# A change to a kernel

A Trainium2 kernel in raw Bass. Each change is traced through the code before it is run; then its result is given, and at the end why.

## The inputs

From the reference program:

~~~python
D_MODEL = 1024
BATCH = 1
SEQ = 512
DEPTH = 1
D_MIX = D_MODEL
ATTN_HEAD_DIM = 64
ATTN_HEADS = (D_MIX // 2) // ATTN_HEAD_DIM
ATTN_KV_HEADS = 2
ATTN_WIDTH = ATTN_HEADS * ATTN_HEAD_DIM
ATTN_KV_WIDTH = ATTN_KV_HEADS * ATTN_HEAD_DIM
WINDOW = 128
BLOCK = 128
ROPE_THETA = 10000.0
GLA_HEADS = 4
GLA_WIDTH = D_MIX - ATTN_WIDTH
GLA_DV = GLA_WIDTH // GLA_HEADS
GLA_DK = GLA_DV // 2
GLA_QK_WIDTH = GLA_HEADS * GLA_DK
GLA_GATE_RANK = 16
GLA_GATE_TAU = 16.0
GLA_CHUNK = 64
D_FF = 2816
PLE_DIM = 256
EPS = 1e-6
IN_SIZES = (ATTN_WIDTH, ATTN_KV_WIDTH, ATTN_KV_WIDTH,
            GLA_QK_WIDTH, GLA_QK_WIDTH, GLA_WIDTH, GLA_GATE_RANK, GLA_WIDTH)
D_IN = sum(IN_SIZES)
DEPTH_2 = 2
CHUNK = 64
Q_BLOCK = 128
ROPE_THETA_2 = 500000.0
ROPE_FRACTION = 4
NORM_EPS = 1e-6
N_MIXERS = 2
DIFF_HEAD_DIM = 64
DIFF_HEADS = D_MODEL // (2 * DIFF_HEAD_DIM)
DIFF_V_DIM = 2 * DIFF_HEAD_DIM
DSA_HEAD_DIM = 64
DSA_HEADS = D_MODEL // DSA_HEAD_DIM
DSA_Q_RANK = D_MODEL // 4
def setup_inputs(seed=0):
    out = dict(first_inputs(seed))
    for name, value in second_inputs(seed + 1).items():
        if name != "x":
            out[name + "_2"] = value
    return out
def setup_inputs(seed=0):
    import zlib
    import numpy as np
    out = dict(_drawn_inputs(seed))
    spreads = {}
    factors = {'q_norm': 7.131,
     'k_norm': 6.378,
     'attn_sinks': 7.237,
     'gla_b_gate': 2.745,
     'ple_gate_norm': 4.716,
     'norm_mix_2': 2.681,
     'norm_mlp_2': 2.733,
     'diff_q_norm_2': 5.074,
     'diff_k_norm_2': 5.011,
     'diff_lam_k1_2': 6.801,
     'diff_subln_2': 4.07,
     'dsa_cq_norm_2': 7.723,
     'dsa_q_norm_2': 8.0,
     'dsa_k_norm_2': 8.0}
    for name, (base, spread) in spreads.items():
        noise = np.random.default_rng([zlib.crc32(name.encode()), seed]).standard_normal(out[name].shape)
        drawn = base * np.exp(spread * noise) if base else spread * noise
        out[name] = __import__('jax').numpy.asarray(drawn.astype(out[name].dtype))
    for name, factor in factors.items():
        out[name] = (out[name] * factor).astype(out[name].dtype)
    return out
~~~

## The kernel

This version passes the check below. Parts that the changes do not touch are left out, as marked.

~~~python
from contextlib import ExitStack
import math
import numpy as np
import concourse.bass as bass
from concourse import mybir
F32 = mybir.dt.float32
F32R = mybir.dt.float32r
BF16 = mybir.dt.bfloat16
I32 = mybir.dt.int32
U8 = mybir.dt.uint8
ALU = mybir.AluOpType
ACT = mybir.ActivationFunctionType
AX = mybir.AxisListType
P = 128
D = 1024
S = 512
KT = D // P
NT = S // P
BC = 256
EPS = 1e-6
BIG = 1e30
HD = 64
# ... lines 23 to 31 left out
PAIR_UNITS = [(g, n) for g in range(KT) for n in (3, 1, 2, 0)]
MASK_UNITS = [(g, n) for n in range(1, NT) for g in range(KT)]
G_FFN1, G_MIX, G_FFN2, G_PLEG, G_PLE, G_MIX0, G_MLP0, G_MIX1, G_MLP1 = range(0, 72, 8)
G_QN, G_KN, G_GLA, G_DQ, G_DK, G_SUB, G_SQ, G_SK, G_CQ, G_BG, G_LQ, G_LK, G_SINK = (
    72, 73, 74, 75, 76, 77, 78, 79, 80, 82, 84, 85, 86)
G_ROWS = 87
NORM_GAIN = [G_FFN1, G_MIX, G_FFN2, G_PLEG, G_MIX0, G_MLP0, G_MIX1, G_MLP1]
def constants():
    c = {}
    p = np.arange(P)
    c["c_ident"] = np.eye(P, dtype=np.float32)
    sel = np.zeros((P, 3, 46), np.float32)
    sel[p, 0, 14 + p // HD] = 1 / HD
    sel[:, 1, 14:16] = 1 / P
# ... lines 46 to 52 stand in the diff
        for i in range(32):
            rot[h0 + 32 + i, h0 + i] = -1
            rot[h0 + i, h0 + 32 + i] = 1
    c["c_rot"] = rot
    d = p % HD
    inv1 = np.power(np.float32(10000.0), -(2 * (d % 32)).astype(np.float32) / np.float32(64))
    inv2 = np.power(np.float32(500000.0), -(2 * (d // 4 % 8)).astype(np.float32) / np.float32(16))
    c["c_inv"] = np.stack([inv1, inv2], 1).astype(np.float32)
    c["c_pos"] = np.arange(S, dtype=np.float32)[None]
    qi, kj = p[:, None], np.arange(2 * P)[None]
    rel = kj - P - qi
    band = np.where((rel <= 0) & (rel > -P), 0, -BIG).astype(np.float32)
    first = np.where(kj < P, -BIG, band).astype(np.float32)
    chunk = np.where((qi < 64) & (np.arange(P)[None] >= 64), -BIG, 0).astype(np.float32)
    c["c_mask"] = np.concatenate([first, band, chunk], 1)
# ... lines 68 to 70 left out
    c["c_level"] = np.stack(lev, 1).astype(np.float32).reshape(P, -1)
    half = np.zeros((P, 2, P), np.float32)
# ... lines 73 to 96 left out
def program(nc, io, out):
# ... lines 98 to 100 left out
    with ctx:
# ... lines 102 to 116 left out
        def alias(name, shape, dt, offset):
            return nc.alloc_sbuf_tensor_at(name, shape, dt, offset=region_at + offset)
        xg_hi = alias("xg_hi", [P, KT, S], F32R, 0)
        xg_lo = alias("xg_lo", [P, KT, S], F32R, KB)
        h_hi = alias("h_hi", [P, KT, S], F32R, 2 * KB)
        h_lo = alias("h_lo", [P, KT, S], F32R, 3 * KB)
        free_x = alias("free_x", [P, 2 * KT, S], F32, 0)
        free_h = alias("free_h", [P, 2 * KT, S], F32, 2 * KB)
        xg2_hi, xg2_lo, h2_hi, h2_lo, free_x2, free_h2 = h_hi, h_lo, xg_hi, xg_lo, free_h, free_x
        level = alias("level", [P, 8, P], U8, 2 * KB + 14 * S * 4)
        wgu = alias("wgu", [16, 256], F32, 2 * KB + 15 * S * 4)
        rstd = alias("rstd", [P, S], F32, 4 * KB)
        rstd_tok = sb("rstd_tok", [P, NT])
        buf_a = sb("buf_a", [P, 2, S])
        buf_b = sb("buf_b", [P, 2, S])
        buf_c = sb("buf_c", [P, 2, S])
        buf_d_at = nc.sbuf_base() if callable(nc.sbuf_base) else nc.sbuf_base
        buf_d = sb("buf_d", [P, 2, S])
# ... lines 135 to 142 stand in the diff
        arena_at = nc.sbuf_base() if callable(nc.sbuf_base) else nc.sbuf_base
        arena = sb("arena", [P, 10752])
        p_hi = nc.alloc_sbuf_tensor_at("p_hi", [P, 2, S], F32R, offset=arena_at + 9728 * 4)
        p_lo = nc.alloc_sbuf_tensor_at("p_lo", [P, 2, S], F32R, offset=arena_at)
        kmask = nc.alloc_sbuf_tensor_at("kmask", [P, NT - 1, 2 * S], BF16, offset=arena_at + 8192 * 4)
        gains = sb("gains", [P, G_ROWS])
        gcol = sb("gcol", [P, 8])
        ident = sb("ident", [P, P])
        ident_bf = sb("ident_bf", [P, P], BF16)
        sel = sb("sel", [P, 3, 46])
        spread = sb("spread", [P, KT * P], F32R)
        rot = sb("rot", [P, P])
        inv = sb("inv", [P, 2])
        mask_bf = sb("mask_bf", [P, 5 * P], BF16)
# ... lines 157 to 167 left out
        def use(name, kind, v=0):
            if name in ("a2", "a3"):
                per = {"_oc": KT, "_hi": 0}.get(kind, KT * NT)
                return sem("pairs" + kind), v + (per if name == "a3" else 0)
            users = {"_hi": ("gla", "sub", "cq"), "_rot": ("gq",), "_sin": ("gq",), "_cos": ("gq",),
                     "_out": ("gq", "gla", "sub", "cq")}.get(kind, tuple(TILES))
            each = {"_rms": lambda n: 1, "_rs": lambda n: 1, "_sq": lambda n: (TILES[n] + 1) // 2,
                    "_msq": lambda n: (TILES[n] + 1) // 2}.get(kind, TILES.get)
            return sem("norm" + kind), v + sum(each(n) for n in users[:users.index(name)])
# ... lines 177 to 185 left out
        def load(e, c, j, src, nk=KT, cols=BC):
            if c >= 2 or not isinstance(j, int):
                e.wait_ge(sem("lo_done"), 2 * j + (c - 1))
            dst = w_raw[:, c % 2, :].rearrange("p (k f) -> p k f", f=BC)[:, 0:nk, 0:cols]
            e.dma_start(dst, src).then_inc(sem(f"landed{c % 2}"), 16)
# ... lines 191 to 202 left out
        def lo(e, c, j=0):
# ... lines 204 to 207 left out
            e.tensor_tensor(w_lo[:, c % 2, 0:n], w_raw[:, c % 2, 0:n], w_hi[:, c % 2, 0:n].bitcast(F32),
                            ALU.subtract).then_inc(sem("lo_done"), 1)
# ... lines 210 to 224 left out
        glr = ssq[0:16, :]
# ... lines 226 to 236 left out
        p0 = [b[:, :, :] for b in (buf_c, buf_d)]
# ... lines 238 to 248 left out
        gkx, qx1, qx2, qx3 = buf_d[:, :, :], free_h[:, 4:6, :], free_h[:, 6:8, 256:512], free_h[:, 6:8, 0:128]
# ... lines 250 to 270 left out
        GN = {
# ... lines 272 to 305 left out
        def _(sp):
            tok = io["x"].rearrange("a (n p) d -> p (a n) d", p=P)
            xin = arena[:, 0:4096].rearrange("p (n d) -> p n d", n=NT)
            stack = buf_d[:, 0, 0:P]
# ... lines 310 to 327 left out
            for g, name in ((G_QN, "q_norm"), (G_KN, "k_norm"), (G_DQ, "diff_q_norm_2"), (G_DK, "diff_k_norm_2"),
                            (G_SQ, "dsa_q_norm_2"), (G_SK, "dsa_k_norm_2")):
                for half in range(2):
                    n_rows += 1
                    sp.dma_start(stack[g:g + 1, HD * half:HD * half + HD], io[name]).then_inc(sem("gain_rows"), 16)
            for g, names in ((G_LQ, ("diff_lam_q1_2", "diff_lam_q2_2")), (G_LK, ("diff_lam_k1_2", "diff_lam_k2_2"))):
                for half in range(2):
                    n_rows += 1
                    sp.dma_start(stack[g:g + 1, HD * half:HD * half + HD], io[names[half]]).then_inc(sem("gain_rows"), 16)
# ... lines 337 to 386 left out
            sp.dma_start(kswap[0:HD, :], kk[HD:P, :]).then_inc(sem("kswap"), 16)
            sp.dma_start(kswap[HD:P, :], kk[0:HD, :]).then_inc(sem("kswap"), 16)
# ... lines 389 to 400 left out
            def gather(r, name, z, i):
# ... lines 402 to 407 left out
                for h in range(2):
                    sp.dma_start(buf_a[HD * h:HD * h + HD, r % 2, :],
                                 z[HD * h:HD * h + 16, 4 * i:4 * i + 4, :]).then_inc(packed(r)[0], 16)
            def scatter(r, z, i):
                sp.wait_ge(sem("rope_sum"), r + 1)
                for h in range(2):
                    sp.dma_start(z[HD * h:HD * h + 16, 4 * i:4 * i + 4, :],
                                 buf_b[HD * h:HD * h + HD, r % 2, :]).then_inc(turned_back(r)[0], 16)
# ... lines 416 to 446 left out
            for h in range(2):
                sp.dma_start(buf_a[HD * h:HD * h + HD, 0, :], qi[HD * h:HD * h + 16, 0:4, :]).then_inc(packed(PACK["qi"])[0], 16)
            sp.wait_ge(*use("kx", "_nrm", 1))
            sp.dma_start(buf_a[0:HD:4, 1, :], ki[0:16, :]).then_inc(packed(PACK["kx"])[0], 16)
            sp.dma_start(ki[HD + 16:P, :], ki[16:HD, :]).then_inc(sem("kswap"), 16)
# ... lines 452 to 454 left out
            for h in range(2):
                sp.dma_start(ki[HD * h:HD * h + 16, :], buf_b[0:HD:4, 1, :]).then_inc(turned_back(PACK["kx"])[0], 16)
# ... lines 457 to 482 left out
        def _(pe):
            def mm(out, lhsT, rhs, start=True, stop=True):
                return pe.matmul(out, lhsT, rhs, start=start, stop=stop)
            def mm3(out, w, a, first, last):
                mm(out, w[0], a[0], first, False)
                mm(out, w[0], a[1], False, False)
                return mm(out, w[1], a[0], False, last)
# ... lines 490 to 507 left out
            def tok_part(c, m, width, per_bank, after=None, a=(xg_hi, xg_lo), mid=None):
                for t in range(NT):
                    dst = two(c, m + t // per_bank)[:, (t % per_bank) * width:(t % per_bank + 1) * width]
                    ts = slice(t * P, (t + 1) * P)
                    for k in range(KT):
                        last = mm3(dst, (a[0][:, k, ts], a[1][:, k, ts]), wtile(c, k, m, width), k == 0, k == KT - 1)
# ... lines 514 to 524 left out
            def stats(p):
                pe.wait_ge(sem("ssq_done"), 7 * (p + 1))
                last = mm(bank[4], mean[:], ssq[:])
                if p in (1, 4, 6):
                    for t in range(NT):
                        last = mm(bank[5][:, t:t + 1], ssq[:, t * P:(t + 1) * P], mean[:, 0:1])
                last.then_inc(sem("ms"), 1)
            hcount = [0]
            def ffn(name, groups, p, gated, between=None, before_down=None):
                for g, tiles in enumerate(groups):
                    c, nb = at[name, g, "up"], tiles if gated else tiles // 2
                    if g == 0:
                        blk(c, a=xg(p), waits=xg_waits(p))
                        stats(p)
# ... lines 539 to 553 left out
            def gn_stat(name, i):
# ... lines 555 to 558 left out
                for j in range(d["pairs"][i].shape[1]):
                    idx = d["tiles"][2 * i + j][2]
                    first, final = 2 * i + j == 0, 2 * i + j == len(d["tiles"]) - 1
                    for n in range(NT):
                        last = mm(bank[4][32 * n:32 * n + 32, 0:P], sel[:, d["sel"], 14 - 2 * idx:46 - 2 * idx],
                                  squares(name, i)[:, j, n * P:(n + 1) * P], first, final)
                last.then_inc(use(name, "_msq")[0], 1)
            def rotate(i):
                pe.wait_ge(*use("gq", "_nrm", i + 1))
                if i >= 2:
                    pe.wait_ge(*use("gq", "_sin", i - 1))
                mm(bank[4 + i % 2], rot[:], buf_a[:, i % 2, :]).then_inc(use("gq", "_rot")[0], 1)
            def gn_step(name, i, rope=False):
                idx = GN[name]["tiles"][i][2]
                if i == 0:
                    pe.wait_ge(*use(name, "_rs", 1))
                if (name, i) == ("sk", 0):
                    pe.wait_ge(sem("dot_relu"), 24)
                before = use(name, "_nrm", i - 1)
# ... lines 578 to 585 stand in the diff
                pe.wait_ge(*packed(r))
                if r:
                    pe.wait_ge(sem("rope_sin"), r)
                mm(bank[5], rot[:], buf_a[:, r % 2, :]).then_inc(sem("rope_rot"), 1)
            pe.wait_ge(sem("const_a"), 16)
            pe.wait_ge(sem("gain_rows"), 16 * 30)
            pe.transpose(bank[7][:, 0:G_ROWS], buf_d[0:G_ROWS, 0, 0:P], ident[0:G_ROWS, 0:G_ROWS]).then_inc(sem("gains_t"), 1)
            pe.wait_ge(sem("x_in"), 16 * NT)
            for k in range(KT):
                if k >= 3:
                    pe.wait_ge(sem("x_copied"), k - 2)
                for n in range(NT):
                    last = pe.transpose(bank[4 + k % 3][:, n * P:(n + 1) * P],
                                        arena[:, n * D + k * P:n * D + (k + 1) * P], ident[:])
                last.then_inc(sem("x_tr"), 1)
            def setup(g):
# ... lines 602 to 604 left out
                mm(bank[7], mean[0:1, :], arena[0:1, 1024:1536]).then_inc(sem("pos_mm"), 1)
                pe.wait_ge(sem("lam_prod"), 1)
                mm(bank[6][:, 0:1], arena[:, 2048:2176], sm[:, 64:65])
                mm(bank[6][:, 1:2], arena[:, 2176:2304], sm[:, 64:65])
                mm(bank[6][:, 8:16], mean[0:8, :], sm[0:8, 66:74]).then_inc(sem("lam_mm"), 1)
# ... lines 610 to 612 left out
            stats(1)
# ... lines 614 to 625 left out
            for m in range(2):
                mm(bank[6 + m], wgu[:, m * P:(m + 1) * P], glr).then_inc(sem("gate_mm"), 1)
# ... lines 628 to 632 left out
            def a1_scores(u):
# ... lines 634 to 636 left out
                for half in range(2):
                    dst = bank[a1_bank(u) + half]
                    if u % 2 == 0:
                        mm(dst, ident_bf[:], first_mask, True, False)
                    else:
                        mm(dst.rearrange("p (b k) -> p b k", b=2), ident_bf[:],
                           band_mask.unsqueeze(1).to_broadcast([P, 2, 2 * P]), True, False)
                for b in range(2):
                    n = 2 * (u % 2) + b
                    for half in range(2):
                        hs = slice(HD * half, HD * half + HD)
                        keys = ak if half == kv else ak_swap
                        first = P if n == 0 else 0
                        last = mm(bank[a1_bank(u) + half][:, b * 256 + first:(b + 1) * 256],
# ... lines 651 to 661 left out
            def a1_values(u):
# ... lines 663 to 666 left out
                for b in range(2):
                    n = 2 * (u % 2) + b
                    for w in ((1,) if n == 0 else (0, 1)):
                        for half in range(2):
                            last = mm(bank[6 + t % 2][HD * half:HD * half + HD, n * P:(n + 1) * P],
                                      av[:, n - 1 + w, kv * HD:(kv + 1) * HD],
# ... lines 673 to 680 left out
            def gla_diagonal(hp):
                for I in range(NT):
                    for half in range(2):
                        hs, at0 = slice(HD * half, HD * half + HD), slice(I * P, (I + 1) * P)
                        last = mm(bank[2 * hp + half][:, at0], gk[hs, hp, at0], gq[hs, hp, at0])
# ... lines 686 to 696 left out
            def gla_level(l):
                pe.wait_ge(sem("gla_k"), FORMED.index(l) + 1)
                pe.wait_ge(sem("gla_q"), (2, 4, 5, 7, 8, 9, 10)[FORMED.index(l)])
                for hp in range(2):
                    for I in range(NT):
                        for half in range(2):
                            hs, q0 = slice(HD * half, HD * half + HD), (hp * NT + I) * HD
                            last = mm(bank[PAIR[l] + half][:, q0:q0 + HD], kl[l][hs, hp, I * P:(I + 1) * P],
                                      ql[l][hs, q0:q0 + HD])
                last.then_inc(sem("gla_s"), 1)
            def gla_cross(dst, hp, J, dq, qmat, q0, slot):
                for half in range(2):
                    hs, at0 = slice(HD * half, HD * half + HD), (J + dq) * P - q0
                    last = mm(bank[dst + half][:, slot * P:(slot + 1) * P], gkx[hs, hp, J * P:(J + 1) * P],
# ... lines 711 to 749 left out
            for h in range(4):
                for I in range(NT):
                    for J in range(I + 1):
                        a = (acc_at[:, 8 * (h % 2) + 4 * (h // 2) + I, :] if I == J else
                             cross_at[:, 6 * h + (J, 4 + J, 3)[I - J - 1], :])
                        last = mm(bank[4 + h][:, I * P:(I + 1) * P], gv[:, J, h * P:(h + 1) * P], a, J == 0, J == I)
# ... lines 756 to 784 left out
            def embed(g):
# ... lines 786 to 797 left out
                else:
                    pe.wait_ge(sem("emb_ssq"), 7)
                    mm(bank[5], mean[:], emb_sum).then_inc(sem("emb_ms"), 1)
                    pe.wait_ge(sem("pos_f32"), 1)
                    mm(bank[7], mean[0:1, :], pos_row).then_inc(sem("pos_mm"), 1)
            ffn("ffn2", GROUPS1, 2, True, between=embed, before_down=p_transpose)
            blk(at["gate"], waits=xg_waits(3))
            stats(3)
# ... lines 806 to 828 left out
            stats(4)
# ... lines 830 to 839 left out
            def pairs_attention(name, dsa, early=False):
# ... lines 841 to 843 left out
                def scores(u):
# ... lines 845 to 855 left out
                    for cc in range(2):
                        hs = slice(HD * cc, HD * cc + HD)
                        mm(score_bank(u, cc)[:, 0:w], q2[hs, g, n * P:(n + 1) * P], k2[hs, g, 0:w], True, False)
                    for cc in range(2):
                        dst = score_bank(u, cc)
                        if dsa:
                            last = mm(dst[:, 0:w], ident_bf[:], kmask[:, n - 1, 0:w], False, True)
                        else:
                            last = mm(dst[:, n * P:w], ident_bf[:], chunk_mask, False, True)
# ... lines 865 to 884 left out
                def values(u):
# ... lines 886 to 893 left out
                    for J in range(n + 1):
                        for cc in range(2 if dsa else 1):
                            if dsa:
                                dst = bank[6][HD * cc:HD * cc + HD, u % NT * P:(u % NT + 1) * P]
                                v = v2[:, J, (2 * g + cc) * HD:(2 * g + cc + 1) * HD]
                            else:
                                dst, v = bank[6 + g % 2][:, n * P:(n + 1) * P], v2[:, J, g * P:(g + 1) * P]
                            last = mm(dst, v, free_x2[:, 8 + 2 * (u % 2) + cc, J * P:(J + 1) * P], J == 0, J == n)
                    last.then_inc(use(name, "_pv")[0], 1)
                def spread_sums(q):
# ... lines 904 to 908 left out
                    for i in range(8):
                        cc = i % 2
                        last = mm(bank[7][HD * cc:HD * cc + HD, i // 2 * P:(i // 2 + 1) * P],
                                  recip3[:, q % 2, i:i + 1].to_broadcast([P, HD]), ident[:])
# ... lines 913 to 942 left out
            def dots(n, heads):
                for hh in heads:
# ... lines 945 to 951 left out
                    hs = slice(HD * (hh % 2), HD * (hh % 2) + HD)
                    mm(bank[6 + u % 2][:, 0:(n + 1) * P], qi[hs, hh // 2, n * P:(n + 1) * P],
# ... lines 954 to 1002 left out
            def first_scores(h):
# ... lines 1004 to 1009 left out
                for cc in range(2):
                    mm(bank0(h)[:, cc, :].rearrange("p (g k) -> p g k", k=P), ident_bf[:],
                       chunk_mask.unsqueeze(1).to_broadcast([P, 4, P]), True, False)
                for g in range(4):
                    for cc in range(2):
                        hs = slice(HD * cc, HD * cc + HD)
                        last = mm(bank0(h)[:, cc, g * P:(g + 1) * P], q2[hs, 4 * h + g, 0:P], k2[hs, 4 * h + g, 0:P],
                                  False, g == 3)
                last.then_inc(sem("n0_s"), 1)
            def first_transposes(h):
                pe.wait_ge(sem("n0_prob"), h + 1)
                for g in range(4):
                    for cc in range(2):
                        part = slice(g * P, (g + 1) * P)
                        last = pe.transpose(bank0(h)[:, cc, part], p0[h][:, cc, part], ident[:])
                last.then_inc(sem("n0_t"), 1)
            def first_values(h):
                pe.wait_ge(sem("n0_ptc"), h + 1)
                pe.wait_ge(sem("evac"), c + 10 + 2 * h)
                for g in range(4):
                    for cc in range(2):
                        head, part = 2 * (4 * h + g) + cc, slice(g * P, (g + 1) * P)
                        last = mm(bank[6 + h][HD * cc:HD * cc + HD, part], v2[:, 0, head * HD:(head + 1) * HD],
                                  pt0[h][:, cc, part])
                last.then_inc(sem("n0_pv"), 1)
            def in_v(b, i):
# ... lines 1036 to 1045 left out
                if j == 10:
                    pe.wait_ge(*use("sq", "_rms", 1))
                    pe.transpose(bank[4][:, P:2 * P], rs_sq[:], ident[:]).then_inc(sem("rs_t"), 1)
# ... lines 1049 to 1059 left out
            stats(6)
# ... lines 1061 to 1083 left out
        def _(act):
# ... lines 1085 to 1091 left out
            def stats(p):
                act.wait_ge(sem("ms"), p + 1)
                last = a(rstd[:], bank[4], ACT.Sqrt, bias=eps[:])
                if p in (1, 4, 6):
                    last = a(rstd_tok[:], bank[5][:, 0:NT], ACT.Sqrt, bias=eps[:])
                last.then_inc(sem("rms"), 1)
            hcount, scount = [0], [0]
            def ffn(name, groups, p, gated, p_next, between=None, before_down=None):
                stats(p)
                for g, tiles in enumerate(groups):
                    c, h0, s0 = at[name, g, "up"], hcount[0], scount[0]
                    hcount[0] += tiles // 2
                    def gated_pair(j, first=False):
# ... lines 1105 to 1111 left out
                        a(hidden(p)[0][:, bass.ds(2 * j, 2), :], buf_d[:], ACT.Copy).then_inc(sem("h_hi_done"), 1)
                        hi(act, c + 3, j)
                    def square_pair(j, first=False):
                        if first:
                            hi(act, c + 2, j)
                        for s_ in range(2):
                            act.wait_ge(sem("hmul"), 2 * j + (h0 + s_ + 1))
                            a(hidden(p)[0][:, bass.ds(4 * j + 2 * s_, 2), :], buf_d[:], ACT.Copy).then_inc(sem("h_hi_done"), 1)
# ... lines 1120 to 1146 left out
            def gn_rms(name):
                act.wait_ge(*use(name, "_msq", len(GN[name]["pairs"])))
                if use(name, "_rs")[1]:
                    act.wait_ge(*use(name, "_rs"))
                a(rs_sq[:], bank[4][:, 0:P], ACT.Sqrt, bias=eps[:]).then_inc(use(name, "_rms")[0], 1)
            def gn_split(name, dst):
                for i, (z, o, idx, g) in enumerate(GN[name]["tiles"]):
                    act.wait_ge(*use(name, "_nrm", i + 1))
                    a(dst[:, o, :], scaled(name, i), ACT.Copy).then_inc(use(name, "_hi")[0], 1)
# ... lines 1156 to 1189 left out
            stats(1)
# ... lines 1191 to 1285 left out
            stats(3)
# ... lines 1287 to 1295 left out
            stats(4)
# ... lines 1297 to 1303 left out
            def pairs_attention(name, dsa):
# ... lines 1305 to 1342 left out
                for u, (g, n) in enumerate(units):
# ... lines 1344 to 1348 left out
                    if dsa and u % NT == 3:
                        act.wait_ge(sem("a3_spread"), u // NT + 1)
                        a(buf_d[:, u // NT % 2, :], bank[7], ACT.Copy).then_inc(sem("a3_rows"), 1)
# ... lines 1352 to 1364 left out
            stats(6)
# ... lines 1366 to 1372 left out
            def up_copies(b, n, dst, done=0, between=None):
                for t in range(n):
# ... lines 1375 to 1378 left out
                    a(dst[:, t, :], pair_bank(b, t), ACT.Copy).then_inc(sem("up_copied") if t < n - 1 else sem("evac"), 1)
# ... lines 1380 to 1427 left out
            def first_exp(h):
                act.wait_ge(sem("n0_m"), h + 1)
                for cc in range(2):
                    for g in range(4):
                        i, part = 4 * cc + g, slice(g * P, (g + 1) * P)
                        head = 2 * (4 * h + g) + cc
                        last = a(p0[h][:, cc, part], bank0(h)[:, cc, part], ACT.Exp, scale=rs_q[:, 0, head:head + 1],
# ... lines 1435 to 1466 left out
        def _(dve):
            chain = [0]
            def link(ins):
                chain[0] += 1
                ins.then_inc(sem("dve_chain"), 1)
                dve.wait_ge(sem("dve_chain"), chain[0])
            def tt(o, x, y, op):
                return dve.tensor_tensor(o, x, y, op)
# ... lines 1475 to 1480 left out
            def fin(p, t):
                dve.wait_ge(sem("xg_hi_done"), 8 * p + t + 1)
                stt(xg(p)[1][:, t, :], x_res[:, t, :], ngain(p, t), xg(p)[0][:, t, :].bitcast(F32),
                    ALU.mult, ALU.subtract).then_inc(sem("xg_done"), 1)
            def stats(p):
                dve.wait_ge(sem("rms"), p + 1)
                link(dve.reciprocal(rstd[:], rstd[:]))
                if p in (1, 4, 6):
                    link(dve.reciprocal(rstd_tok[:], rstd_tok[:]))
            def evac_scaled(c, dst, j=0, ms=(0, 1)):
                dve.wait_ge(sem("pe_blk"), 2 * j + (c + 1))
                for m in ms:
                    last = tt(dst[:, m, :], two(c, m), rstd[:], ALU.mult)
                last.then_inc(sem("evac"), 1)
            def evac_tok(c, dst, f0):
                dve.wait_ge(sem("pe_blk"), c + 1)
                for t in range(NT):
                    last = ts(dst[:, t, f0:f0 + BC], two(c, t // 2)[:, (t % 2) * BC:(t % 2 + 1) * BC],
# ... lines 1499 to 1511 left out
            def ffn(name, groups, p, gated, scale, p_next, between=None, before_down=None):
                hid_hi, hid_lo = hidden(p)
                stats(p)
                for g, tiles in enumerate(groups):
                    c, h0, s0 = at[name, g, "up"], hcount[0], scount[0]
                    hcount[0] += tiles // 2
                    def gated_pair(j, first=False):
# ... lines 1519 to 1523 left out
                        tt(buf_d[:], buf_b[:], buf_c[:], ALU.mult).then_inc(sem("hmul"), 1)
                        dve.wait_ge(sem("h_hi_done"), j + (h0 + 1))
                        tt(hid_lo[:, bass.ds(2 * j, 2), :], buf_d[:], hid_hi[:, bass.ds(2 * j, 2), :].bitcast(F32),
                           ALU.subtract).then_inc(sem("h_done"), 1)
                        lo(dve, c + 3, j)
                    def square_pair(j, first=False):
                        if first:
                            lo(dve, c + 2, j)
                        for s_ in range(2):
                            evac_scaled(c + s_, buf_b, j)
                            dve.wait_ge(sem("evac"), 2 * j + (c + s_ + 1))
                            stt(buf_d[:], buf_b[:], 0.0, buf_b[:], ALU.max, ALU.mult).then_inc(sem("hmul"), 1)
                            dve.wait_ge(sem("h_hi_done"), 2 * j + (h0 + s_ + 1))
                            ht = bass.ds(4 * j + 2 * s_, 2)
                            tt(hid_lo[:, ht, :], buf_d[:], hid_hi[:, ht, :].bitcast(F32),
                               ALU.subtract).then_inc(sem("h_done"), 1)
                            if s_ or not first:
                                lo(dve, c + 2 + s_, j)
                    pair, n_pairs = (gated_pair, tiles // 2) if gated else (square_pair, tiles // 4)
                    if g == 0:
                        pair(0, first=True)
                    if gated:
                        scount[0] += tiles // 2
                    with dve.Fori(1 if g == 0 else 0, n_pairs) as j:
                        pair(j)
                    if before_down and g == 0:
                        before_down()
                    c = at[name, g, "down"]
                    for i in range(4):
                        residual(c, i, scale, p_next if g == len(groups) - 1 else None)
# ... lines 1554 to 1568 stand in the diff
                o = scaled(name, i) if isinstance(o, int) else o
                if g is None:
                    ins = tt(o, spread_bank(i), z, ALU.mult)
                else:
                    ins = stt(o, spread_bank(i), g, z, ALU.mult, ALU.mult)
                ins.then_inc(use(name, "_nrm")[0], 1)
            def gq_out(i, o):
                dve.wait_ge(*use("gq", "_rot", i + 1))
                tt(buf_b[:, i % 2, :], bank[4 + i % 2], sin_t[:], ALU.mult).then_inc(use("gq", "_sin")[0], 1)
                dve.wait_ge(*use("gq", "_sin", i + 1))
                dve.wait_ge(*use("gq", "_cos", i + 1))
                tt(o, buf_b[:, i % 2, :], buf_c[:, i % 2, :], ALU.add).then_inc(use("gq", "_out")[0], 1)
            def gq_rope(part):
                tiles = GN["gq"]["tiles"]
                for i in part:
# ... lines 1584 to 1588 left out
            def rope(r):
# ... lines 1590 to 1592 left out
                tt(buf_b[:, r % 2, :], bank[5], sin_t[:], ALU.mult).then_inc(sem("rope_sin"), 1)
                dve.wait_ge(sem("rope_sin"), r + 1)
                dve.wait_ge(sem("rope_cos"), r + 1)
                tt(buf_b[:, r % 2, :], buf_b[:, r % 2, :], buf_a[:, r % 2, :], ALU.add).then_inc(sem("rope_sum"), 1)
            def gn_split(name, dhi, dlo, rsqrt=True):
# ... lines 1598 to 1601 left out
                for i, (z, o, idx, g) in enumerate(tiles):
# ... lines 1603 to 1607 left out
                    tt(dlo[:, o, :], scaled(name, i), dhi[:, o, :].bitcast(F32), ALU.subtract).then_inc(use(name, "_out")[0], 1)
# ... lines 1609 to 1612 left out
            def angles(k):
                dve.wait_ge(sem("pos_mm"), k + 1)
                ang, turns, r = buf_a[:, 0, :], buf_a[:, 1, :], buf_b[:, 0, :]
                link(ts(ang, bank[7], 1024.0, inv[:, k:k + 1], ALU.mult, ALU.mult))
                link(ts(turns, ang, 1 / TWO_PI, ROUND, ALU.mult, ALU.add))
                link(ts(turns, turns, -ROUND, None, ALU.add))
                left, src = TWO_PI, ang
                for _ in range(3):
                    part = few_bits(left)
                    link(stt(r, turns, -part, src, ALU.mult, ALU.add))
                    left, src = left - part, r
                link(stt(r, turns, -left, r, ALU.mult, ALU.add))
                link(ts(sin_t[:], r, 3.1415925, -3.1415925, ALU.min, ALU.max))
                link(stt(cos_t[:], sin_t[:], -1.0, sin_t[:], ALU.mult, ALU.max))
                ts(cos_t[:], cos_t[:], -1.0, math.pi / 2, ALU.mult, ALU.add).then_inc(sem("angles"), 1)
            def setup(g):
                if g == 1:
                    dve.wait_ge(sem("lam_exp"), 1)
                    link(ts(no_sinks, bank[6][:, 8:16], -1024.0, None, ALU.mult))
                    link(tt(gcol[:, 4:5], sm[:, 75:76], sm[:, 74:75], ALU.subtract))
                    link(ts(gcol[:, 4:5], gcol[:, 4:5], -LAM_INIT, None, ALU.add))
# ... lines 1634 to 1637 left out
                dve.tensor_copy(spread[:], arena[:, 3072:4096])
                link(dve.tensor_copy(mask_bf[:], arena[:, 0:5 * P]))
                tt(sm[:, 64:65], gains[:, G_LQ:G_LQ + 1], gains[:, G_LK:G_LK + 1], ALU.mult)
                ts(sm[0:8, 66:74], ident[0:8, 0:8], gains[0:8, G_SINK:G_SINK + 1], None, ALU.mult).then_inc(sem("lam_prod"), 1)
            dve.memset(buf_d[:, 0, 0:P], 0.0).then_inc(sem("zeroed"), 1)
# ... lines 1643 to 1647 left out
            dve.tensor_copy(gains[:], bank[7][:, 0:G_ROWS]).then_inc(sem("gains_c"), 1)
            dve.wait_ge(sem("gains_c"), 1)
            for i, g in enumerate((G_QN, G_DQ, G_SQ)):
                ts(gcol[:, i:i + 1], gains[:, g:g + 1], HD ** -0.5, None, ALU.mult)
            ts(gcol[:, 3:4], gains[:, G_SUB:G_SUB + 1], 1.0 - LAM_INIT, None, ALU.mult)
            link(dve.tensor_copy(ident_bf[:], ident[:]))
            for t in range(KT):
                dve.wait_ge(sem("x_tr"), t + 1)
                dve.tensor_copy(x_res[:, t, :], bank[4 + t % 3]).then_inc(sem("x_copied"), 1)
                if t:
                    fin(0, t - 1)
                if t == 3:
                    lo(dve, 0)
            fin(0, KT - 1)
# ... lines 1662 to 1668 stand in the diff
                lo(dve, c + 2 + i)
            dve.wait_ge(sem("pe_blk"), c + 3)
            tt(ak, two(c + 2, 0), rstd[:], ALU.mult)
            for t in range(NT):
                last = ts(av[:, t, :], two(c + 2, 1)[:, t * P:(t + 1) * P], rstd_tok[:, t:t + 1], None, ALU.mult)
# ... lines 1674 to 1679 stand in the diff
            dve.tensor_copy(level[:].rearrange("p a c -> p (a c)"), free_h[:, 12:14, :].rearrange("p a c -> p (a c)"))
            evac_scaled(c + 4, gq)
            lo(dve, c + 6)
            dve.wait_ge(sem("gate_mm"), 2)
            for m in range(2):
                last = ts(buf_a[:, m, :], bank[6 + m], gains[:, G_BG + m:G_BG + m + 1], None, ALU.add)
            last.then_inc(sem("gate_read"), 1)
            dve.wait_ge(sem("gate_read"), 1)
            ts(buf_b[:], buf_a[:], 0.0, None, ALU.min)
            stt(buf_c[:], buf_a[:], -1.0, buf_a[:], ALU.mult, ALU.max).then_inc(sem("gate_abs"), 1)
            gn_rsqrt("gq")
            dve.wait_ge(sem("gate_ln"), 1)
            link(tt(buf_b[:], buf_b[:], buf_c[:], ALU.subtract))
            def gate_sums(m):
                for t in range(NT):
                    last = dve.tensor_tensor_scan(cum[:, m * S + t * P:m * S + (t + 1) * P], one[:].to_broadcast([P, P]),
                                                  buf_b[:, m, t * P:(t + 1) * P], 0.0, ALU.mult, ALU.add)
                return last
            gate_sums(0)
            evac_scaled(c + 5, gk)
            lo(dve, c + 7)
            gate_sums(1).then_inc(sem("cum"), 1)
            dve.wait_ge(sem("cum"), 1)
            c4 = cum.rearrange("p (m t s) -> p m t s", t=NT, s=P)
            def gla_args(l):
                b = blocks(cum, l)
                ref = b[:, :, 0, LEVELS[l] - 1:LEVELS[l]].to_broadcast([P, S // LEVELS[l], LEVELS[l]])
                tt(blocks(flat(kl[l]), l)[:, :, 0, :], ref, b[:, :, 0, :], ALU.subtract)
                tt(odd(ql[l], l), b[:, :, 1, :], ref, ALU.subtract).then_inc(sem("gla_d"), 1)
            def gla_keys(l):
                dve.wait_ge(sem("gla_e"), (2, 4, 5, 8, 9, 10, 11)[FORMED.index(l)])
                ke = blocks(flat(kl[l]), l)[:, :, 0, :]
                tt(ke, ke, blocks(flat(gk), l)[:, :, 0, :], ALU.mult).then_inc(sem("gla_k"), 1)
# ... lines 1713 to 1715 left out
            for m in range(2):
                last = tt(qx2[:, m, :].rearrange("p (t s) -> p t s", s=P), c4[:, m, 2:4, :],
# ... lines 1718 to 1729 left out
            tt(gkx.rearrange("p m (t s) -> p (m t) s", s=P), c4.rearrange("p m t s -> p (m t) s")[:, :, P - 1:P].to_broadcast([P, 2 * NT, P]),
               c4.rearrange("p m t s -> p (m t) s"), ALU.subtract).then_inc(sem("gla_d"), 1)
            for m in range(2):
                last = tt(qx3[:, m, :], c4[:, m, 3, :], c4[:, m, 2, P - 1:P].to_broadcast([P, P]), ALU.add)
            link(last)
            for m in range(2):
                last = tt(qx3[:, m, :], qx3[:, m, :], c4[:, m, 1, P - 1:P].to_broadcast([P, P]), ALU.add)
# ... lines 1737 to 1741 left out
            tt(gkx, gkx, gk, ALU.mult).then_inc(sem("gla_kx"), 1)
            def a1_max(h):
                so = 16 * (h % 2)
                dve.wait_ge(sem("a1_s"), h + 1)
                link(dve.tensor_reduce(sm[:, so:so + 4],
# ... lines 1747 to 1750 left out
                link(stt(low, sm[:, so:so + 4].rearrange("p (a b) -> p a b", b=2), -1.0, sink, ALU.mult, ALU.min))
                tt(sm[:, so + 12:so + 16].rearrange("p (a b) -> p a b", b=2), low, sink, ALU.subtract).then_inc(sem("a1_m"), 1)
            def a1_norm(h):
                so = 16 * (h % 2)
                dve.wait_ge(sem("a1_exp"), h + 1)
                link(tt(sm[:, so + 8:so + 12], sm[:, so + 8:so + 12], sm[:, so + 12:so + 16], ALU.add))
                link(dve.reciprocal(sm[:, so + 8:so + 12], sm[:, so + 8:so + 12]))
                pv = a1_p(h).rearrange("p a (b k) -> p (a b) k", k=2 * P)
                tt(pv, pv, sm[:, so + 8:so + 12].unsqueeze(2).to_broadcast([P, 4, 2 * P]), ALU.mult).then_inc(sem("a1_prob"), 1)
            def a1_lo(t):
                dve.wait_ge(sem("a1_hi"), t + 1)
                tt(h_lo[:, t, :], bank[6 + t % 2], h_hi[:, t, :].bitcast(F32), ALU.subtract).then_inc(sem("a1_out"), 1)
# ... lines 1763 to 1769 left out
            def gla_diagonal(hp):
                dve.wait_ge(sem("gla_s"), hp + 1)
                own = acc_at.rearrange("p (h m i) q -> p h m i q", h=2, m=2)[:, :, hp, :, :]
                for half in range(2):
                    last = tt(own[:, half, :, :], bank[2 * hp + half].rearrange("p (i q) -> p i q", q=P),
# ... lines 1775 to 1799 left out
            for hp in range(2):
                gla_diagonal(hp)
            a1_lo(3)
            gla_acc(0)
            gla_args(6)
            gla_acc(1)
            gla_acc(2)
            gla_keys(6)
            for l in USED[3:]:
                gla_acc(l)
            dve.wait_ge(sem("gog_silu"), 2)
            for h in range(4):
                dve.wait_ge(sem("gla_pv"), h + 1)
# ... lines 1813 to 1820 stand in the diff
            def p_split():
                dve.wait_ge(sem("p_hi"), 1)
                dve.tensor_tensor(p_lo[:], psum[:, 6:8, :], p_hi[:].bitcast(F32), ALU.subtract).then_inc(sem("p_lo"), 1)
            def embed(g):
                if g == 0:
                    lo(dve, at["proj"] + 2)
                    dve.wait_ge(sem("p_in"), 32)
                    dve.tensor_copy(pos_row, arena[0:1, 1024:1536].bitcast(I32)).then_inc(sem("pos_f32"), 1)
                else:
                    angles(1)
                    dve.wait_ge(sem("emb_rms"), 1)
                    link(dve.reciprocal(emb_rms, emb_rms))
                    for t in range(KT):
                        last = stt(emb[:, t, :], emb[:, t, :], gains[:, G_PLE + t:G_PLE + t + 1], emb_rms, ALU.mult, ALU.mult)
                    link(last)
            ffn("ffn2", GROUPS1, 2, True, 0.5, 3, between=embed, before_down=p_split)
            stats(3)
            c = at["gate"]
            for i in range(4):
                evac_scaled(c + i, buf_a)
                dve.wait_ge(sem("sig"), i + 1)
                ei, si = emb[:, 2 * i:2 * i + 2, :], sig[:, 2 * i:2 * i + 2, :]
                link(tt(ei, ei, si, ALU.mult))
                for t in (2 * i, 2 * i + 1):
                    tt(x_res[:, t, :], x_res[:, t, :], emb[:, t, :], ALU.add).then_inc(sem("ple_x"), 1)
                lo(dve, c + 2 + i)
# ... lines 1847 to 1854 stand in the diff
            gn_rsqrt("dq")
            dve.wait_ge(sem("tables"), 2)
            for i in range(4):
                evac_scaled(c + 4 + i, k2[:, 2 * i:2 * i + 2, :])
                lo(dve, c + 6 + i)
                for t in (range(4), range(4, 8), (), ())[i]:
                    gn_scale("dq", t)
                if i in (1, 2):
                    rope(i - 1)
            gn_rsqrt("dk")
            for i in range(4):
                evac_tok(c + 8 + i, v2, i * BC)
                lo(dve, c + 10 + i)
                for t in (range(4), range(4, 8), (), ())[i]:
# ... lines 1869 to 1871 left out
            def pairs_attention(name, dsa, between=None, early=False):
                units = MASK_UNITS if dsa else PAIR_UNITS
                def smax(u):
# ... lines 1875 to 1878 left out
                    if dsa:
                        link(ins)
                        ins = tt(sm[:, so:so + 2], sm[:, so:so + 2], rs_q[:, n, 2 * g:2 * g + 2], ALU.mult)
                    ins.then_inc(use(name, "_m")[0], 1)
                def norm(u):
                    w, so = (units[u][1] + 1) * P, 8 * (u % 4)
                    dve.wait_ge(*use(name, "_exp", u + 1))
                    link(dve.reciprocal(sm[:, so + 4:so + 6], sm[:, so + 2:so + 4]))
# ... lines 1887 to 1889 left out
                    link(tt(sm[:, so + 5:so + 6], sm[:, so + 5:so + 6], gcol[:, 4:5], ALU.mult))
# ... lines 1891 to 1896 left out
                def divide(q):
# ... lines 1898 to 1901 left out
                    tt(buf_c[:, q % 2, :], bank[6], buf_d[:, q % 2, :], ALU.mult).then_inc(sem("a3_raw"), 1)
                def out_tile(g):
                    dve.wait_ge(*use(name, "_hi", g + 1))
                    n, g0 = 1 + g // 2, 4 * (g % 2)
                    part = slice(n * P, (n + 1) * P)
                    tt(h2_lo[:, g0:g0 + 4, part], buf_c[:, g % 2, :].rearrange("p (a q) -> p a q", q=P),
                       h2_hi[:, g0:g0 + 4, part].bitcast(F32), ALU.subtract).then_inc(use(name, "_oc")[0], 1)
# ... lines 1909 to 1920 left out
                        recips(u // NT)
                    if dsa and u % NT == 0 and u:
                        divide(u // NT - 1)
                    if dsa and u % NT == 1 and u > NT:
                        out_tile(u // NT - 1)
                    if between:
                        between(u)
                if dsa:
                    divide(len(units) // NT - 1)
                    out_tile(len(units) // NT - 1)
            pairs_attention("a2", False)
            gn_split("sub", h2_hi, h2_lo)
            for i in range(4):
# ... lines 1934 to 1941 stand in the diff
                row = index_score[n]
                return (row, row[:, 1, P:2 * P]) if n == 3 else (row[:, 0:(n + 1) * P], row[:, n * P:(n + 1) * P])
            def index_sum(n, between=None):
                w = (n + 1) * P
                sc, last = score_row(n)
                for hh in range(8):
                    u = 8 * (n - 1) + hh
                    dve.wait_ge(sem("dot_relu"), u + 1)
                    if hh == 0:
                        ts(sc, halves(n, buf_c[:, u % 2, 0:w]), widx[:, n, 0:1], None, ALU.mult).then_inc(sem("dot_acc"), 1)
                    else:
                        dve.wait_ge(sem("dot_acc"), u)
                        stt(sc, halves(n, buf_c[:, u % 2, 0:w]), widx[:, n, hh:hh + 1], sc, ALU.mult, ALU.add).then_inc(sem("dot_acc"), 1)
# ... lines 1955 to 1957 left out
                link(tt(last, last, chunk_mask, ALU.add))
# ... lines 1959 to 1983 left out
            dve.tensor_scalar(widx, bank[7].rearrange("p (n f) -> p n f", f=P)[:, :, HD:HD + 8],
                              (8 ** -0.5) * (HD ** -0.5), None, ALU.mult).then_inc(sem("widx_read"), 1)
# ... lines 1986 to 2030 left out
            def first_max(h):
# ... lines 2032 to 2035 left out
                link(dve.tensor_reduce(m, heads8(bank0(h)), AX.X, ALU.max, negate=True))
                rs = rs_q[:, 0, 8 * h:8 * h + 8].rearrange("p (g c) -> p c g", c=2)
                m = m.rearrange("p (c g) -> p c g", c=2)
                tt(m, m, rs, ALU.mult).then_inc(sem("n0_m"), 1)
            def first_norm(h):
                dve.wait_ge(sem("n0_exp"), h + 1)
                r = sm0[:, 3 * h + 2, :]
                link(dve.reciprocal(r, sm0[:, 3 * h + 1, :]))
                tt(heads8(p0[h]), heads8(p0[h]), r.unsqueeze(2).to_broadcast([P, 8, P]), ALU.mult).then_inc(sem("n0_prob"), 1)
            def first_lo(h):
                dve.wait_ge(sem("n0_hi"), h + 1)
                tt(h2_lo[:, 4 * h:4 * h + 4, 0:P], bank[6 + h].rearrange("p (a q) -> p a q", q=P),
                   h2_hi[:, 4 * h:4 * h + 4, 0:P].bitcast(F32), ALU.subtract).then_inc(sem("n0_oc"), 1)
# ... lines 2049 to 2081 left out
        def _(pool):
            def add_squares(ready, done, r0, d0, dst):
                for t in range(1, KT):
                    pool.wait_ge(sem(ready), r0 + t + 1)
                    if t == 1:
                        ins = pool.tensor_tensor(dst, sq[:, 0, :], sq[:, 1, :], ALU.add)
                    else:
                        pool.wait_ge(sem(done), d0 + t - 1)
                        ins = pool.tensor_tensor(dst, dst, sq[:, t % 2, :], ALU.add)
                    ins.then_inc(sem(done), 1)
            def fin(p):
                add_squares("sq_done", "ssq_done", 8 * p, 7 * p, ssq[:])
# ... lines 2094 to 2133 left out
            def lo_parts(c):
# ... lines 2135 to 2137 left out
                for q in range(4):
                    part = slice(q * S, (q + 1) * S)
                    last = pool.tensor_tensor(w_lo[:, c % 2, part], w_raw[:, c % 2, part], w_hi[:, c % 2, part].bitcast(F32),
                                              ALU.subtract)
# ... lines 2142 to 2151 left out
def kernel(**inputs):
# ... lines 2153 to 2156 left out
    given = {name: np.ascontiguousarray(inputs[name]) for name in INPUTS}
# ... lines 2158 to 2164 left out
~~~

## The check

Each version is built for the chip and then run in the instruction-level simulator with its race detector on. The run must end, and the outputs must be finite and agree with the reference within bounds. A version can fail by a data race, a semaphore race, a deadlock, NaN or inf, wrong values, a read of memory that it has not written, or a refusal by the build. The simulator fills memory that was never written with NaN and refuses most reads of bytes that still belong to an earlier tile.

## Change 1, to the kernel above

~~~diff
--- before.py
+++ after.py
@@ -46,7 +46,8 @@
     sel[:, 2, 14:16] = 1 / 256
     c["c_sel"] = sel.reshape(P, -1)
     spread = np.zeros((P, KT * P), np.float32)
-    spread[np.arange(KT * P) // HD, np.arange(KT * P)] = 1
+    for r0 in (0, 32):
+        spread[r0 + np.arange(KT * P) // HD, np.arange(KT * P)] = 1
     c["c_spread"] = spread
     rot = np.zeros((P, P), np.float32)
     for h0 in (0, HD):
@@ -135,8 +136,7 @@
         ssq = alias("ssq", [P, S], F32, 4 * KB + S * 4)
         sq = alias("sq", [P, 2, S], F32, 4 * KB + 2 * S * 4)
         rs_hi = alias("rs_hi", [P, S], F32R, 4 * KB + S * 4)
-        rs_lo = nc.alloc_sbuf_tensor_at("rs_lo", [P, S], F32R, offset=buf_d_at)
-        rs_wide = buf_d[:, 1, :]
+        rs_part = nc.alloc_sbuf_tensor_at("rs_part", [P, 2, P], F32R, offset=buf_d_at)
         rs_sq = sb("rs_sq", [P, P])
         cos_t = sb("cos_t", [P, S])
         sin_t = sb("sin_t", [P, S])
@@ -578,8 +578,7 @@
                 if before[1] > 0:
                     pe.wait_ge(*before)
                 dst = spread_bank(i)
-                mm(dst, spread[:, idx * P:(idx + 1) * P], rs_hi[:], True, False)
-                mm(dst, spread[:, idx * P:(idx + 1) * P], rs_lo[:], False, True).then_inc(use(name, "_bc")[0], 1)
+                mm(dst, spread[0:64, idx * P:(idx + 1) * P], rs_hi[0:64, :]).then_inc(use(name, "_bc")[0], 1)
                 if rope and i >= 1:
                     rotate(i - 1)
             def rope_turn(r):
@@ -1554,15 +1553,17 @@
                     if between and g < 2:
                         between(g)
             def rs_clear():
-                link(dve.memset(rs_wide, 0.0))
+                link(dve.memset(ssq[0:64, :], 0.0))
             def gn_rsqrt(name):
                 dve.wait_ge(*use(name, "_rms", 1))
                 link(dve.reciprocal(rs_sq[:], rs_sq[:]))
+                link(dve.tensor_copy(rs_part[:, 0, :], rs_sq[:]))
+                link(tt(rs_part[:, 1, :], rs_sq[:], rs_part[:, 0, :].bitcast(F32), ALU.subtract))
                 for n in range(NT):
-                    last = dve.tensor_copy(rs_wide[0:16, n * P:(n + 1) * P], rs_sq[32 * n:32 * n + 16, :])
-                link(last)
-                link(dve.tensor_copy(rs_hi[:], rs_wide))
-                tt(rs_lo[:], rs_wide, rs_hi[:].bitcast(F32), ALU.subtract).then_inc(use(name, "_rs")[0], 1)
+                    for part in range(2):
+                        last = dve.tensor_copy(rs_hi[32 * part:32 * part + 16, n * P:(n + 1) * P],
+                                               rs_part[32 * n:32 * n + 16, part, :])
+                last.then_inc(use(name, "_rs")[0], 1)
             def gn_scale(name, i):
                 z, o, idx, g = GN[name]["tiles"][i]
                 dve.wait_ge(*use(name, "_bc", i + 1))
@@ -1662,7 +1663,6 @@
             lo(dve, 1)
             ffn("ffn1", GROUPS1, 0, True, 0.5, 1, between=setup)
             c = at["mix"]
-            rs_clear()
             stats(1)
             for i in range(2):
                 evac_scaled(c + i, aq[:, 2 * i:2 * i + 2, :])
@@ -1674,6 +1674,7 @@
             last.then_inc(sem("evac"), 1)
             lo(dve, c + 4)
             dve.wait_ge(sem("pe_blk"), c + 4)
+            rs_clear()
             tt(glr, two(c + 3, 0)[0:16, :], rstd[0:16, :], ALU.mult).then_inc(sem("evac"), 1)
             lo(dve, c + 5)
             dve.wait_ge(sem("mix_const"), 32)
@@ -1813,8 +1814,6 @@
                 if h % 2:
                     dve.wait_ge(*use("gla", "_sq", h // 2 + 1))
                 stt(gla_o[:, h, :], bank[4 + h], gains[:, G_GLA:G_GLA + 1], gog[:, h, :], ALU.mult, ALU.mult).then_inc(sem("gla_oc"), 1)
-            rs_clear()
-            rs_clear()
             gn_split("gla", h_hi, h_lo)
             for i in range(4):
                 residual(at["wout1"], i, 1.0, 2)
@@ -1847,8 +1846,8 @@
                 for t in (2 * i, 2 * i + 1):
                     fin(4, t)
             c = at["diff"]
+            stats(4)
             rs_clear()
-            stats(4)
             for i in range(4):
                 evac_scaled(c + i, q2[:, 2 * i:2 * i + 2, :])
                 lo(dve, c + 2 + i)
@@ -1934,8 +1933,8 @@
                 residual(at["wout2"], i, 1.0, 5)
             ffn("mlp0", GROUPS2, 5, False, 1.0, 6)
             c = at["dsa"]
+            stats(6)
             rs_clear()
-            stats(6)
             def halves(n, v):
                 return v.rearrange("p (a k) -> p a k", a=2) if n == 3 else v
             def score_row(n):
~~~

### Trace

1. Hunks in order.
 - `constants`: `c_spread` gains a second set of ones at rows 32 to 47.
 - Allocations: `rs_lo` and `rs_wide` go; `rs_part` [P, 2, P] F32R appears at `buf_d_at`.
 - `gn_step`: two matmuls over K=128 become one over `spread[0:64]` and `rs_hi[0:64]`; `_bc` still gets 1.
 - `rs_clear` and `gn_rsqrt`: the clear targets `ssq[0:64, :]`; the split into high and low parts is done in `rs_part`, then eight copies go into `rs_hi`; `_rs` still gets 1.
 - "mix": `rs_clear()` moves from before `stats(1)` to after the `pe_blk >= c + 4` wait, before the write of `glr`.
 - "gla": two `rs_clear()` calls are removed.
 - "diff" and "dsa": `rs_clear()` moves behind `stats(4)` and `stats(6)`.

2. The constant. `r0 + np.arange(1024) // 64` runs from 0 to 15 and from 32 to 47, so it stays inside 128 rows. For tile idx, columns idx*128 to idx*128+127 hold ones in rows 2idx, 2idx+1, 32+2idx and 33+2idx. The copy `dve.tensor_copy(spread[:], arena[:, 3072:4096])` moves all 128 rows into `spread`. The load into `arena` is left out, but that copy reads every row. Would another reader of `spread` count rows twice? The printed `spread_sums` uses `recip3` and `ident`, and no printed line but `gn_step` reads `spread`.

3. The memory under `rs_hi`. `ssq = alias("ssq", [P, S], F32, 4 * KB + S * 4)` and `rs_hi = alias("rs_hi", [P, S], F32R, 4 * KB + S * 4)` are the same bytes. So the memset of `ssq[0:64]` zeroes rows 0 to 63 of `rs_hi`. Zero has the same bits in both dtypes. The matmul reads rows 0:64: rows 0:16 (high) and 32:48 (low) come from `gn_rsqrt`, rows 16:32 and 48:64 from the memset. All are written provided that a clear comes before the first use and that nothing dirties the gap rows afterwards.

4. `gn_rsqrt` itself. After `_rms`, the reciprocal over `rs_sq` is linked. `rs_part[:, 0, :]` receives the F32R rounding and is linked. `rs_part[:, 1, :]` receives the remainder and is linked. Then for n=0, part=0: `rs_hi[0:16, 0:128]` from `rs_part[0:16, 0]`. For n=1, part=1: `rs_hi[32:48, 128:256]` from `rs_part[32:48, 1]`. For n=3, part=1: `rs_hi[32:48, 384:512]` from `rs_part[96:112, 1]`. Every partition start is a multiple of 32, and each copy has one input, so the Trainium skill's warning on two SBUF inputs in different quadrants does not apply. The subtract has both inputs at partition 0.
 Are rows 16:32 of each block of `rs_sq` finite? The statistic matmuls write `bank[4][32 * n:32 * n + 32, 0:P]` for all four n, and Sqrt adds eps, so unused rows give sqrt(eps). Their reciprocal is finite, and they are not copied into `rs_hi` anyway.

5. The increment sits on the last of eight copies. Are the other seven covered? The PSUM page says that VectorE's queue is strict FIFO, and the eight outputs are disjoint, so the last completion stands behind the others. All eight read `rs_part` after the linked subtract. PE enters through `pe.wait_ge(*use(name, "_rs", 1))`. Counts per name remain one, which `use` assumes with `lambda n: 1`.

6. The matmul. For output rows 0:64, row 2idx adds 1*high and row 32+2idx adds 1*low; for output rows 64:128, rows 2idx+1 and 33+2idx do; the other rows add zero. The result is high+low in fp32, as the two accumulated products gave. Defaults are `start=True, stop=True`, so the bits of the bank are cleared and the output overwritten; no second matmul into that group is needed. Both operands begin at partition 0 with 64 rows, and both are F32R. N is 512, which is one bank. Could the 64-row tile collide with a different row tile in the same bank? `rotate` and the statistic use the full 128 rows; 64-row and 128-row products already follow one another in one bank in `a1_scores`. The output bank is fixed by `spread_bank` and still waits on `before`.

7. `rs_part` and `buf_d`. It takes 2*128*4 = 1024 bytes, inside `buf_d[:, 0, 0:256]`. The old `rs_lo` covered all of `buf_d[:, 0, :]` in the same function after the same `_rms` wait, and `rs_wide` covered `buf_d[:, 1, :]`. Does the new write arrive before a reader of `buf_d` has ended? Its only new gap against the old sequence is a few linked DVE instructions, which no other engine waits on; the old first write, to `rs_wide`, was just as early but in the other half. For "gla", `gkx` is in `buf_d` and PE reads it in `gla_cross`. DVE has waited `gla_pv` up to 4 before, and those PE value products use the crossed results, so `gkx` is dead. PE no longer reads `buf_d` for the norms, which only shortens lifetimes.

8. Moved clear in "mix". Readers of `ssq` for p=1 are the PE products in `stats`; `last.then_inc(sem("ms"), 1)` is on the last, after the `bank[5]` ones. ACT waits `ms`, then increments `rms`, and DVE's `stats(1)` waits `rms`. The clear comes later on DVE, so the read is finished. Pool's writes of `ssq` are finished too, because PE waited `ssq_done >= 7 * (p + 1)`.
 Does the clear destroy `glr = ssq[0:16, :]`? The order is `rs_clear()` with its link, then `tt(glr, ...)`, so `glr` is written after the zeroes. The gate matmuls read it; DVE waits `gate_mm >= 2` before `gn_rsqrt("gq")` overwrites rows 0:16. Rows 16:64 keep zero until then, and rows 0:16 are rewritten over all 512 columns. This suspicion closes at `dve.wait_ge(sem("gate_mm"), 2)`.

9. Removed clears in "gla". The old ones repaired `buf_d`, which `gkx` had dirtied. The new gap rows lie in `ssq`, and between "gq" and "gla" the printed writers of those bytes are `glr` (rows 0:16, before) and the copies (rows 0:16 and 32:48). Pool's `fin(2)` needs the squares of the new residual, which come from the `wout1` residual after `gn_split("gla", ...)`. Omitted alias definitions could still place something on `ssq`; no printed line does.

10. "diff" and "dsa". Pool's `fin(4)` and `fin(6)` leave nonzero sums in `ssq`, and the clear zeroes rows 0 to 63 afresh. Had it stayed before `stats(4)`, it would have raced with PE; it now stands after the `rms` wait. It is followed by "dq", "dk", "sub", and in dsa by "cq", "kx", "sq", "sk" in whichever order; the next `ssq` writer is `fin(5)` or `fin(7)`, after the residuals that depend on those norms. Pool's `fin(2)`, `fin(3)`, `fin(5)` and `fin(7)` rewrite all of `ssq` from `sq`, so zeroes left there do no harm.

11. Rewrite of `rs_hi` for the next name against PE's earlier read. The old `tensor_copy(rs_hi[:], rs_wide)` stood behind the same `_rms` wait. `_rms` follows `_msq`, a PE increment on that name's statistic; a norm product issued earlier on PE is finished by then, because matmuls complete in program order. The new write, also behind `_rms`, keeps that order.

12. Chain count. `gn_rsqrt` has three links as before, `rs_clear` one per call; `chain[0]` is counted where the code runs, so fewer calls only shift the values consistently.

13. Weighing. No fault was met on the printed lines. The riskiest access is the zeroing of `ssq[0:64]`, which shares bytes with the statistic operand and with `glr`; it closes through `dve.wait_ge(sem("rms"), p + 1)` in `stats` and through the write of `glr` behind the linked clear. The remaining doubt is an unseen user of `ssq` between norms. The forecast is a pass.

Verdict before the run: it passes the check (chance of passing: 85 in 100).

### Result

The version read memory that it had not written, or went out of bounds.

~~~text
RuntimeError: Attempt to read data for sbuf tensor rs_hi_60 (id: 27) accessed memory that's potentially conflicting with
  - ssq_58 (line 119, 
~~~

## Trying a fix

The message, cut after "(line 119,", refuses a read of rs_hi_60 because its bytes conflict with ssq_58. The two names are aliases at `4 * KB + S * 4`. Changed `rs_clear` zeroes `ssq[0:64, :]`; `gn_rsqrt` then writes only rows 0:16 and 32:48 through `rs_hi`. The product reads `rs_hi[0:64, :]`, so rows 16:32 and 48:64 are still bytes of `ssq`. The old full copy into `rs_hi` gave that name every row. A repair can write the zeroes through `rs_hi`, in F32R; `rstd` times 0.0 does so, since every clear follows a `stats` that leaves `rstd` finite. In "mix", `glr`, also `ssq`, is written after the clear. Clearing behind `gate_mm` leaves no `ssq` write between clear and use. The same function serves "diff" and "dsa".

~~~diff
--- before.py
+++ after.py
@@ -1554,5 +1554,5 @@
                         between(g)
             def rs_clear():
-                link(dve.memset(ssq[0:64, :], 0.0))
+                link(ts(rs_hi[0:64, :], rstd[0:64, :], 0.0, None, ALU.mult))
             def gn_rsqrt(name):
                 dve.wait_ge(*use(name, "_rms", 1))
@@ -1675,5 +1675,4 @@
             lo(dve, c + 4)
             dve.wait_ge(sem("pe_blk"), c + 4)
-            rs_clear()
             tt(glr, two(c + 3, 0)[0:16, :], rstd[0:16, :], ALU.mult).then_inc(sem("evac"), 1)
             lo(dve, c + 5)
@@ -1683,4 +1682,5 @@
             lo(dve, c + 6)
             dve.wait_ge(sem("gate_mm"), 2)
+            rs_clear()
             for m in range(2):
                 last = ts(buf_a[:, m, :], bank[6 + m], gains[:, G_BG + m:G_BG + m + 1], None, ALU.add)
~~~

All 64 rows read by the norm product are now written as `rs_hi`: the gaps by the clear, the others by the copies. In "mix" both gate products have read `glr` before the clear, and `rstd` still holds the reciprocals of `stats(1)`. Each clear keeps one link, so no count changes. The remaining risk is a left-out writer over these bytes between two norms of one phase, which the old full rewrite would have hidden. A pass is more likely than not. Chance of passing: 77 in 100.

The patched version passed the check.

The run confirms that zeroes written through `rs_hi` satisfy the check; the patched version was not run on a chip. The patch only quiets the check: the same rows get the same zeroes. In "mix" it moves the clear from before the write of `glr`, on which the gate products depend, to behind the wait for `gate_mm`. "in F32R" as a need is unproven by this run. The new write and the move were not tested apart, so the run does not show that the move is needed: `glr` writes only rows 0:16, and `gn_rsqrt` rewrites those through `rs_hi`. By the printed code the clear could also stand directly before `gn_rsqrt("gq")`.

## Why change 1 failed

The rule that decides the case, that bytes belong to the name that last wrote them, comes from the check's text and the message. Before the change, `dve.tensor_copy(rs_hi[:], rs_wide)` wrote all 128 rows under the name that was read.

On a chip the bytes at one address are zero whichever name wrote them, and the ordering traced holds, so by the code only the checker objects (not run).

The trace in hindsight. Step 3 starts from "So the memset of `ssq[0:64]` zeroes rows 0 to 63 of `rs_hi`", which is true of the bytes, and goes wrong at "All are written provided that a clear comes before the first use". It assumed that a write under an alias counts as a write of the tensor read. The check says that the simulator "refuses most reads of bytes that still belong to an earlier tile", and the two `alias` lines with equal offsets, beside copies covering only `rs_hi[32 * part:32 * part + 16, ...]`, showed that half of the rows read had no writer named `rs_hi`.

Steps 8 and 9 follow values through `glr` and the gap rows without asking which name owned them, and step 10 does the same for the later clears. Step 13 picked the right access as the riskiest, but closed it by ordering alone, and ordering was not the fault.

To carry over. When a change leaves a buffer read under one name while some of its bytes are written through another name, as where a full write is narrowed to parts, list for every row read the name through which it was last written. For most reads, that name must be the one read; there, right values at the address alone do not satisfy this simulator.
